# A change to a kernel

A Trainium2 kernel in Tile. Each change is traced through the code before it is run; then its result is given, and at the end why.

## The inputs

From the reference program:

~~~python
D_MODEL = 1024
BATCH = 1
SEQ = 256
DEPTH = 2
HEAD_DIM = 64
MEM_DIM = D_MODEL // 4
MEM_HEADS = MEM_DIM // HEAD_DIM
MEM_LEN = 256
FOX_DIM = D_MODEL - MEM_DIM
FOX_HEADS = FOX_DIM // HEAD_DIM
CONV_DIM = D_MODEL - MEM_DIM
CONV_WIDTH = 31
Q_BLOCK = 128
D_FF = ((8 * D_MODEL // 3 + 127) // 128) * 128
N_EXPERTS = 8
TOP_K = 2
EXPERT_FF = 7 * D_MODEL // 2
EXPERT_BLOCK = 128
N_FOX = (DEPTH + 1) // 2
N_CONV = DEPTH // 2
EPS = 1e-6
NEG_INF = -1e30
DEPTH_2 = 1
CHUNK = 64
N_DIFF_HEADS = 4
N_SB_HEADS = 8
DIFF_WIDTH = N_DIFF_HEADS * 2 * HEAD_DIM
SB_WIDTH = N_SB_HEADS * HEAD_DIM
MIX_WIDTH = DIFF_WIDTH + SB_WIDTH
IN_WIDTH = 3 * MIX_WIDTH
D_FF_2 = 4 * D_MODEL
ROPE_THETA = 10000.0
NORM_EPS = 1e-6
N_MOD = 6
_drawn_inputs = setup_inputs
def setup_inputs(seed=0):
    out = dict(first_inputs(seed))
    for name, value in second_inputs(seed + 1).items():
        if name != "x":
            out[name + "_2"] = value
    return out
def setup_inputs(seed=0):
    import zlib
    import numpy as np
    out = dict(_drawn_inputs(seed))
    spreads = {}
    factors = {'norm_mix': 3.631,
     'norm_mem': 8.0,
     'g_mq': 8.0,
     'g_mk': 8.0,
     'fox_g_q': 8.0,
     'fox_g_k': 7.895,
     'conv_b_in': 3.987,
     'conv_dw_b': 3.052,
     'conv_ln_g': 4.541,
     'conv_ln_b': 5.178,
     'ada_b_2': 3.416,
     'mix_norm_g_2': 8.0,
     'lambda_q1_2': 8.0,
     'lambda_k1_2': 8.0,
     'lambda_k2_2': 8.0,
     'diff_subln_g_2': 158.892,
     'ffn_norm_g_2': 18.603,
     'final_norm_g_2': 23.795}
    for name, (base, spread) in spreads.items():
        noise = np.random.default_rng([zlib.crc32(name.encode()), seed]).standard_normal(out[name].shape)
        drawn = base * np.exp(spread * noise) if base else spread * noise
        out[name] = __import__('jax').numpy.asarray(drawn.astype(out[name].dtype))
    for name, factor in factors.items():
        out[name] = (out[name] * factor).astype(out[name].dtype)
    return out
~~~

## The kernel

This version passes the check below. Parts that the changes do not touch are left out, as marked.

~~~python
import math
from contextlib import ExitStack
import numpy as np
import concourse.bass as bass
import concourse.tile as tile
from concourse import mybir
from concourse._compat import with_exitstack
F32 = mybir.dt.float32
F32R = mybir.dt.float32r
BF = mybir.dt.bfloat16
I32 = mybir.dt.int32
U32 = mybir.dt.uint32
# ... lines 13 to 19 left out
T = 256
# ... lines 21 to 29 left out
class Ring:
    def __init__(self, slots):
        self.slots = list(slots)
    def alloc(self, shape, dtype, name):
        pool, tag = s = self.slots.pop(0)
        self.slots.append(s)
# ... lines 36 to 38 left out
        self.slots = list(slots) + self.slots
    def drop(self, pool):
        self.slots = [s for s in self.slots if s[0] is not pool]
# ... lines 42 to 44 left out
class Stream:
    def __init__(self, nc, specs, raw, hi, lo, ahead):
        self.nc, self.specs = nc, specs
        self.raw, self.hi, self.lo, self.ahead = raw, hi, lo, ahead
        self.tiles = {}
        self.units = [(i, a) for i, s in enumerate(specs) for a in range(0, s.a, s.na)]
# ... lines 51 to 56 left out
    def issue(self, n=None):
        while self.nd < (len(self.specs) if n is None else n):
# ... lines 59 to 63 left out
            s = self.specs[self.nd]
            t = self.raw.alloc([128, s.a, s.b], F32, "wraw")
            self.rowner[self.raw.last] = self.nd
            for src, c0, c1 in s.parts:
                self.nc.sync.dma_start(t[:, :, c0:c1], src)
            self.tiles[self.nd] = t
            self.nd += 1
    def prep(self):
# ... lines 72 to 74 left out
        s = self.specs[i]
# ... lines 76 to 78 left out
        nc.scalar.activation(h, r, AF.Copy)
# ... lines 80 to 84 left out
        self.npr += 1
        if a + s.na >= s.a:
            del self.tiles[i]
            self.freed = i + 1
            self.issue()
    def run_ahead(self, n=None):
        lim = min(self.ndone + (self.ahead if n is None else n), len(self.units))
        while self.npr < lim and all(self.owner.get(r.slots[0], -1) < self.ndone for r in (self.hi, self.lo)):
            self.prep()
    def take(self, n):
        while self.npr < self.nt + n:
            self.prep()
        u = [self.pairs.pop(self.nt + j) for j in range(n)]
        self.nt += n
        return u
    def grow(self, pool, n):
        self.hi.add([(pool, f"h{i}") for i in range(n)])
        self.lo.add([(pool, f"l{i}") for i in range(n)])
    def shrink(self, pool):
        self.hi.drop(pool)
        self.lo.drop(pool)
    def clear_of(self, pool):
        assert all(self.owner.get((pool, t), -1) < self.ndone for t in
                   [f"{a}{i}" for a in "hl" for i in range(8)])
    def done(self, n):
        self.ndone += n
        self.run_ahead()
def two_blocks(tc, A, out, stop=None):
    nc = tc.nc
    top = ExitStack()
    const = top.enter_context(tc.tile_pool(name="const", bufs=1))
    keep = top.enter_context(tc.tile_pool(name="keep", bufs=1))
    ringA = top.enter_context(tc.tile_pool(name="ringA", bufs=1))
    hlA = top.enter_context(tc.tile_pool(name="hlA", bufs=1))
    psp = top.enter_context(tc.tile_pool(name="psp", bufs=1, space=PSUM))
    dram = top.enter_context(tc.tile_pool(name="dram", bufs=1, space=DRAM))
    top.enter_context(tc.manual_schedule())
    def bank(i, shape=(128, 512)):
        return psp.tile(list(shape), F32, name=f"b{i}", tag=f"b{i}", bufs=1)
    V, S, G, PE = nc.vector, nc.scalar, nc.gpsimd, nc.tensor
    def col(w, c0, n):
        v = w.rearrange("(k p) n -> p k n", p=128)
        if n == 512:
            return [Spec([(v[:, k:k + 4, c0:c0 + n], 0, n)], 4, n, 2) for k in (0, 4)]
        if n == 256:
            return [Spec([(v[:, :, c0:c0 + n], 0, n)], 8, n, 4)]
        return [Spec([(v[:, k:k + 4, c0:c0 + n], 0, n)], 4, n, 2) for k in (0, 4)]
    def rows(w, r0, n):
        return [Spec([(w[r:r + 256, :].rearrange("(c p) n -> p c n", p=128), 0, D)], 2, D, 1)
                for r in range(r0, r0 + n, 256)]
    def blocks(n):
        return [(c, min(512, n - c)) for c in range(0, n, 512)]
    specs = []
    fw = A["fox_w_in"][0]
    for c0, n in ((2304, 268), (0, 512), (512, 512), (1024, 512), (1536, 512), (2048, 256)):
        specs += col(fw, c0, n)
    specs += col(A["w_mem_kv"][0], 0, 512)
    specs += rows(A["fox_w_out"][0], 0, D)
    def ffn_blocks(width):
        b = blocks(width)
        return b[-1:] + b[:-1] if b[-1][1] < 512 else b
    def ffn_specs(gs, down, width):
        r, prev = [], None
        for c0, n in ffn_blocks(width):
            for g in gs:
                r += col(g, c0, n)
            if prev is not None:
                r += rows(down, *prev)
            prev = (c0, n)
        return r + rows(down, *prev)
    specs += ffn_specs((A["ffn_w_gate"][0], A["ffn_w_up"][0]), A["ffn_w_down"][0], FFN_W)
    cw = A["conv_w_in"][0]
    cv = cw.rearrange("(k p) n -> p k n", p=128)
    specs += col(A["w_mem_kv"][1], 0, 512)
    for c in range(6):
        if c == MQ_AT:
            specs += col(cw, 1536, 256)
        specs.append(Spec([(cv[:, :, c * 128:c * 128 + 128], 0, 128),
                           (cv[:, :, 768 + c * 128:768 + c * 128 + 128], 128, 256)], 8, 256, 4))
    co = A["conv_w_out"][0]
    specs += rows(co, 768, 256) + rows(co, 0, 768)
    prev = None
    for e in range(NE):
        for c0, n in blocks(EXP_W):
            specs += col(A["moe_w_gate"][0, e], c0, n) + col(A["moe_w_up"][0, e], c0, n)
            if prev is not None:
                specs += rows(*prev)
            prev = (A["moe_w_down"][0, e], c0, n)
    specs += rows(*prev)
    moe_end = len(specs)
    for c0 in (1536, 2048, 2560, 0, 512, 1024):
        specs += col(A["w_in_2"][0], c0, 512)
    specs += rows(A["w_out_2"][0], 512, 512) + rows(A["w_out_2"][0], 0, 512)
    specs += ffn_specs((A["w_ff1_2"][0],), A["w_ff2_2"][0], FF2_W)
    slotsA = [(ringA, f"r{i}") for i in range(4)]
    raw = Ring(slotsA)
    W = Stream(nc, specs, raw, Ring([(hlA, f"h{i}") for i in range(5)]),
               Ring([(hlA, f"l{i}") for i in range(5)]), 4)
    x_in = A["x"][0].rearrange("(b p) d -> b p d", p=128)
    h = keep.tile([128, 2, D], F32, name="h")
    growp = top.enter_context(tc.tile_pool(name="grow", bufs=2))
    def pool(es, name, bufs, side=None):
        return es.enter_context(tc.tile_pool(name=name, bufs=bufs, side=side, reuse_waits="tile"))
    def grow_load(ap, eng=None):
        g = growp.tile([128, D], F32, name="grow")
        (eng or nc.sync).dma_start(g, ap[None, :].to_broadcast([128, D]))
        return g
    nc.sync.dma_start(h[:, 0], x_in[0])
    gmix0 = grow_load(A["norm_mix"][0])
    W.issue(1)
# ... lines 195 to 202 left out
    causal = const.tile([128, 128], BF, name="causal")
    V.tensor_scalar(causal, jp, 0.0, NEG, op0=OP.is_gt, op1=OP.mult)
# ... lines 205 to 241 left out
    def param_columns():
        b = bank(7)
        PE.transpose(b[:, 0:NR], prm, ident[0:NR, 0:NR])
        S.activation(P, b[:, 0:NR], AF.Copy)
# ... lines 246 to 261 left out
        S.activation(dst, src, AF.Square, accum_out=ss)
# ... lines 263 to 267 left out
    def split(src, hi_, lo_):
        S.activation(hi_, src, AF.Copy)
        V.tensor_tensor(lo_, src, hi_.bitcast(F32), op=OP.subtract)
    def turn(src, n, th, tl, k0, tb, banks):
        for g in range(0, n, 4):
            m = min(4, n - g)
            b = bank(banks[(g // 4) % len(banks)])
            for j in range(m):
                PE.transpose(b[:, j * 128:j * 128 + 128], src[:, (g + j) * 128:(g + j) * 128 + 128], ident)
            v = b.rearrange("p (j t) -> p j t", t=128)[:, 0:m]
            sl = slice(tb * 128, tb * 128 + 128)
            split(v, th[:, k0 + g:k0 + g + m, sl], tl[:, k0 + g:k0 + g + m, sl])
    def mm3(o, xh, xl, wh, wl, first, last):
        PE.matmul(o, xh, wh, start=first, stop=False)
        PE.matmul(o, xl, wh, start=False, stop=False)
        PE.matmul(o, xh, wl, start=False, stop=last)
    def gemm_col(o, xt, n, tbs=(0, 1), outer=False):
        th, tl = xt
        nu = 8 // (4 if n == 256 else 2)
        na = 8 // nu
        def one(u, i, tb):
            wh, wl = u
            for kk in range(na):
                k = i * na + kk
                mm3(o[tb], th[:, k, tb * 128:tb * 128 + 128], tl[:, k, tb * 128:tb * 128 + 128],
                    wh[:, kk, :], wl[:, kk, :], k == 0, k == 7)
        if outer:
            us = W.take(nu)
            for tb in tbs:
                for i, u in enumerate(us):
                    one(u, i, tb)
                    if tb == tbs[-1]:
                        W.done(1)
                    yield
        else:
            for i in range(nu):
                u = W.take(1)[0]
                for tb in tbs:
                    one(u, i, tb)
                    if tb == tbs[-1]:
                        W.done(1)
                    yield
    def gemm_row(o, ht, chunks, first, last, outer=False, tbs=(0, 1)):
# ... lines 311 to 319 left out
        if outer:
            us = W.take(nch)
            for tb in tbs:
                for i, u in enumerate(us):
# ... lines 324 to 326 left out
                    yield
        else:
            for i in range(nch):
                u = W.take(1)[0]
                for tb in tbs:
# ... lines 332 to 334 left out
                    yield
    def run(g):
        for _ in g:
            pass
    class Bg:
        def __init__(self, g=None):
            self.g = g
        def pump(self, n=1):
            for _ in range(n):
                if self.g is None:
                    return
                try:
                    next(self.g)
                except StopIteration:
                    self.g = None
        def finish(self):
            while self.g is not None:
                self.pump()
# ... lines 353 to 355 left out
    def new_xt():
        return (xtp[0].tile([128, 8, T], F32R, name="xth"), xtp[0].tile([128, 8, T], F32R, name="xtl"))
# ... lines 358 to 362 left out
    def norm_turn(src, grow, xt, tb, banks):
        turn(norm_only(src, grow), 8, xt[0], xt[1], 0, tb, banks)
    def heads_stats(pss, nh):
        ss = work.tile([128, 16], F32, name="ssh")
        for i, ps in enumerate(pss):
            sq = work.tile([128, 512], F32, name="sq")
            S.activation(sq[:, 0:nh * 64], ps, AF.Square)
            V.reduce_sum(ss[:, i * nh:i * nh + nh], sq[:, 0:nh * 64].rearrange("p (h d) -> p h d", d=64),
                         axis=AX.X)
        return rstd(ss[:, 0:len(pss) * nh], len(pss) * nh, 64)
    def heads_apply(ps, r, nh, dst):
        V.tensor_tensor(dst, ps.rearrange("p (h d) -> p h d", d=64),
                        r[:, :, None].to_broadcast([128, nh, 64]), op=OP.mult)
    def run_with(g, hooks):
        i = 0
        for _ in g:
            i += 1
            if i in hooks:
                hooks[i]()
    def heads_turn(src, w, nh, gain, dst, tb, b):
        for j in range(nh):
            PE.transpose(b[0:w, j * 128:j * 128 + 128], src[:, j, 0:w], ident)
        S.activation(dst[0:w, :, tb * 128:tb * 128 + 128],
                     b[0:w].rearrange("p (j t) -> p j t", t=128)[:, 0:nh], AF.Copy, scale=gain)
    def soft_head(ap, qT, kT, vv, kd, hq, causal_mask, Lb, O, oc, vcol, rinv, ri, vw=64,
                  copy=None):
        n0 = 128 if causal_mask is not None else 256
        L = bank(Lb)
        PE.matmul(L[:, 0:n0], qT[0:kd, hq, 0:128], kT[0:kd, hq, 0:n0], start=True,
                  stop=causal_mask is None)
        if causal_mask is not None:
            PE.matmul(L[:, 0:128], identb, causal_mask, start=False, stop=True)
        PE.matmul(L[:, n0:n0 + 256], qT[0:kd, hq, 128:256], kT[0:kd, hq, 0:256], start=True,
                  stop=causal_mask is None)
        if causal_mask is not None:
            PE.matmul(L[:, n0 + 128:n0 + 256], identb, causal_mask, start=False, stop=True)
        cell = {}
        def stats():
            mx = work.tile([128, 2], F32, name="mx", bufs=3)
            V.reduce_max(mx[:, 0:1], L[:, 0:n0], axis=AX.X, negate=True)
            V.reduce_max(mx[:, 1:2], L[:, n0:n0 + 256], axis=AX.X, negate=True)
            p = cell["p"] = ap.tile([128, 512], F32, name="p", bufs=3)
            S.activation(p[:, 0:n0], L[:, 0:n0], AF.Exp, bias=mx[:, 0:1], accum_out=rinv[:, 0, ri:ri + 1])
            S.activation(p[:, n0:n0 + 256], L[:, n0:n0 + 256], AF.Exp, bias=mx[:, 1:2],
                         accum_out=rinv[:, 1, ri:ri + 1])
            return second
        def second():
            nb = n0 // 128 + 2
            b = L
            for j in range(nb):
                PE.transpose(b[:, j * 128:j * 128 + 128], cell["p"][:, j * 128:j * 128 + 128], ident)
            pT = ap.tile([128, 512], F32, name="pT")
            (copy or V.tensor_copy)(pT[:, 0:nb * 128], b[:, 0:nb * 128])
            def third():
                n = n0 // 128
# ... lines 418 to 424 stand in the diff
    def o_norm(ap, O, rinv, h0, nh, tb, w=64):
        n = nh * w
        V.reciprocal(rinv[:, tb, h0:h0 + nh], rinv[:, tb, h0:h0 + nh])
        o = ap.tile([128, 512], F32, name="on")
        V.tensor_tensor(o[:, 0:n].rearrange("p (h d) -> p h d", d=w),
                        O[tb][:, 0:n].rearrange("p (h d) -> p h d", d=w),
                        rinv[:, tb, h0:h0 + nh, None].to_broadcast([128, nh, w]), op=OP.mult)
        return o
    def mem_load(i, m):
        g = grow_load(A["norm_mem"][i])
        for tb in range(2):
            nc.sync.dma_start(m[:, tb], A["mem"][0, tb * 128:tb * 128 + 128])
        return g, [m[:, 0], m[:, 1]]
    def mem_norm(gr):
        r = []
        for m in gr[1]:
            ss = work.tile([128, 1], F32, name="ss", bufs=4)
            x = scr.tile([128, D], F32, name="xn")
            S.activation(x, m, AF.Square, accum_out=ss)
            r.append(rstd(ss, 1, D))
        for m, q in zip(gr[1], r):
            V.scalar_tensor_tensor(m, m, q, gr[0], op0=OP.mult, op1=OP.mult)
        return gr[1]
    def mem_kv(i, o, mkT, mv, ap, Tb):
        r = heads_stats([o[tb][:, 0:256] for tb in range(2)], 4)
        for tb in range(2):
            S.activation(mv[:, tb], o[tb][:, 256:512], AF.Copy)
        def apply():
            kn = [ap.tile([128, 4, 64], F32, name="kn") for tb in range(2)]
            for tb in range(2):
                heads_apply(o[tb][:, 0:256], r[:, 4 * tb:4 * tb + 4], 4, kn[tb])
            def fin():
                for tb in range(2):
                    heads_turn(kn[tb], 64, 4, pc(f"gmk{i}", n=64), mkT, tb, bank(Tb[tb]))
            return fin
        return apply
    def mq_heads(i, o, mqT, ap, Tb):
        r = heads_stats(o, 4)
        def apply():
            qn = [ap.tile([128, 4, 64], F32, name="kn") for tb in range(2)]
            for tb in range(2):
                heads_apply(o[tb], r[:, 4 * tb:4 * tb + 4], 4, qn[tb])
            def fin():
                for tb in range(2):
                    heads_turn(qn[tb], 64, 4, gsc[0:64, 1 + i:2 + i], mqT, tb, bank(Tb[tb]))
            return fin
        return apply
    def pipeline(jobs, lag, after={}):
# ... lines 473 to 491 stand in the diff
    ap = pool(ph, "att", 2)
    a1 = pool(ph, "att1", 1)
    u0 = new_xt()
# ... lines 495 to 502 stand in the diff
    mqT = a1.tile([64, 4, T], F32, name="mqT")
    mkT = a1.tile([64, 4, T], F32, name="mkT")
    mv = a1.tile([128, 2, 256], F32, name="mv")
    dwr = [ap.tile([128, 512], F32, name="p", bufs=3) for i in range(2)]
    for i in range(2):
        nc.sync.dma_start(dwr[i][0:31, 0:384], A["conv_dw"][0, :, i * 384:i * 384 + 384])
    cs = a1.tile([128, 2, 12], F32, name="cs")
    ncs = a1.tile([128, 2, 12], F32, name="ncs")
    rinv = op_.tile([128, 2, 16], F32, name="rinv", bufs=1)
    lf = a1.tile([128, 2, 12], F32, name="lf")
    lt = a1.tile([128, 2, 12], F32, name="lt")
    o = [bank(4), bank(5)]
    g = gemm_col([o[0][:, 0:268], o[1][:, 0:268]], u0, 268, outer=True)
    for i in range(4):
        next(g)
    turn(xn1, 8, u0[0], u0[1], 0, 1, [2, 3])
    run(g)
    for tb in range(2):
        V.tensor_tensor(lf[:, tb], o[tb][:, 0:12], bfx, op=OP.add)
    st_ = {}
    st_["mq"] = mq_heads(0, [o[tb][:, 12:268] for tb in range(2)], mqT, ap, (6, 7))
    V.scalar_tensor_tensor(lt, lf, -1.0, lf, op0=OP.mult, op1=OP.max)
    S.activation(lt, lt, AF.Exp, scale=-1.0)
    S.activation(lt, lt, AF.Ln, bias=onec)
    def forget():
        V.scalar_tensor_tensor(lf, lf, 0.0, lt, op0=OP.min, op1=OP.subtract)
# ... lines 529 to 541 stand in the diff
        V.tensor_copy(cs, cb[:, 0:24].rearrange("p (b h) -> p b h", b=2))
        V.tensor_scalar(ncs, cs, -1.0, None, op0=OP.mult)
    o = [bank(2), bank(3)]
    run_with(gemm_col(o, u0, 512), {2: forget, 3: columns, 7: cumulate})
    def qk_block(o, qh, kh):
        nh = qh[1] + kh[1]
        r = heads_stats(o, 8)
        qas = []
        for tb in range(2):
            qa = ap.tile([128, 8, 66], F32, name="qa")
            G.memset(qa[:, :, 64:66], 1.0)
            if qh[1]:
                G.tensor_copy(qa[:, 0:qh[1], 65], cs[:, tb, qh[0]:qh[0] + qh[1]])
            if kh[1]:
                G.tensor_copy(qa[:, qh[1]:nh, 64], ncs[:, tb, kh[0]:kh[0] + kh[1]])
            qas.append(qa)
# ... lines 558 to 568 stand in the diff
                        heads_turn(qa[:, g:g + 4], 66, 4, P[0:66, R["fgk"]:R["fgk"] + 1],
                                   kT[:, kh[0] + g - qh[1]:kh[0] + g - qh[1] + 4], tb, b)
        return apply, fin
    ap_, fin = qk_block(o, (0, 8), (0, 0))
    o = [bank(0), bank(1)]
    run_with(gemm_col(o, u0, 512), {1: lambda: st_["mq"](), 4: ap_, 8: fin})
    ap_, fin = qk_block(o, (8, 4), (0, 4))
    mx_ = mem_norm(mld)
    mT = new_xt()
    o = [bank(2), bank(3)]
    def turn_mem0(tb):
        turn(mx_[tb], 8, mT[0], mT[1], 0, tb, [4, 5])
    run_with(gemm_col(o, u0, 512), {4: ap_, 6: lambda: turn_mem0(0), 8: fin})
    ap_, fin = qk_block(o, (0, 0), (4, 8))
    OO = {}
    oT = []
    acc0 = [[], []]
    def bg0():
        ob = [bank(0), bank(1)]
        yield from gemm_col(ob, u0, 512)
        for tb in range(2):
            S.activation(vN[:, tb, 0:512], ob[tb], AF.Copy)
        obs = [bank(6)[:, 0:256], bank(7)[:, 0:256]]
        yield from gemm_col(obs, u0, 256)
        yield
        for tb in range(2):
            S.activation(vN[:, tb, 512:768], obs[tb], AF.Copy)
        ob = [bank(0), bank(1)]
        yield from gemm_col(ob, mT, 512)
        yield
        f = mem_kv(0, ob, mkT, mv, ap, (6, 7))
        yield
        f = f()
# ... lines 602 to 608 stand in the diff
        acc0[1] += [bank(6), bank(7)]
        yield from gemm_row(acc0, oT[0], [0, 1, 2, 3], True, False, outer=True)
    bg = Bg(bg0())
    bg.pump(3)
    turn_mem0(1)
    ap_()
    bg.pump(2)
    def O_of(half):
        if half not in OO:
# ... lines 618 to 649 stand in the diff
                            acc[tb][n], op=OP.add)
    def out_proj(xt, order, add, norm, turned, acc, bks, more=0):
        es = ExitStack()
        if more:
            hlB = pool(es, "hlB", 1, "right")
            W.grow(hlB, more)
        g = gemm_row(acc, xt, order, False, True, outer=True)
        for i in range(len(order)):
            next(g)
        if more:
            W.shrink(hlB)
        add(acc, 0)
        x0 = norm(0)
        for i in range(min(5, len(order))):
            next(g)
        turned(x0, 0, bks[0:2])
        run(g)
        if more:
            W.clear_of(hlB)
        es.close()
        add(acc, 1)
        x1 = norm(1)
        return lambda: turned(x1, 1, bks[2:4])
    def dump():
        for tb in range(2):
            nc.sync.dma_start(out[0, tb * 128:tb * 128 + 128], h[:, tb])
        lv.close()
        top.close()
# ... lines 678 to 685 stand in the diff
                  lambda x, tb, bk: turn(x, 8, z0[0], z0[1], 0, tb, bk), acc0, (2, 3, 4, 5))
    po.close()
    if stop == "fox":
        t1()
        return dump()
    def ffn(xt, width, gated, t1, finish, tick=lambda: None, free=lambda b: None, near_end=lambda: None):
        with ExitStack() as es:
            fp = pool(es, "ffn", 2)
            acc = [[bank(4), bank(5)], [bank(6), bank(7)]]
            prev = None
            rot = 0
            bl = ffn_blocks(width)
            def ticked(g):
                for _ in g:
                    tick()
            for fi, (c0, n) in enumerate(bl):
                gv = [bank(rot)[:, 0:n], bank(rot + 1)[:, 0:n]]
                g = gemm_col(gv, xt, n, outer=fi == 0)
                if fi == 0:
                    for i in range(2 if n == 256 else 4):
                        next(g)
                    t1()
                ticked(g)
                hn = [fp.tile([128, 512], F32, name=f"sg{tb}") for tb in range(2)]
                for tb in range(2):
                    S.activation(hn[tb][:, 0:n], gv[tb], AF.Silu if gated else AF.Relu)
                if gated:
                    r2 = (rot + 2) % 4
                    gv = [bank(r2)[:, 0:n], bank(r2 + 1)[:, 0:n]]
                    ticked(gemm_col(gv, xt, n))
                for tb in range(2):
                    V.tensor_tensor(hn[tb][:, 0:n], gv[tb], hn[tb][:, 0:n], op=OP.mult)
                free(rot if gated else 2)
                if prev is not None:
                    ticked(gemm_row(acc, prev[0], list(range(prev[1] // 128)), prev[2], False))
                ht = (fp.tile([128, 4, T], F32R, name="hth"), fp.tile([128, 4, T], F32R, name="htl"))
                for tb in range(2):
                    turn(hn[tb], n // 128, ht[0], ht[1], 0, tb, [(rot if gated else 2) + tb])
                prev = (ht, n, fi == 0)
                rot = (rot + 2) % 4 if gated else 0
            near_end()
            g = gemm_row(acc, prev[0], list(range(prev[1] // 128)), False, True, outer=True)
            for i in range(prev[1] // 128):
                next(g)
            finish(acc, 0)
            run(g)
            finish(acc, 1)
    colsA = const.tile([128, 48], F32, name="colsA")
    ad = ExitStack()
    adp = pool(ad, "ada", 2)
# ... lines 736 to 745 left out
    def ada():
        for j in range(12):
            m = adp.tile([128, 512], F32, name="adm", bufs=3)
            for k in range(8):
                t = ada_t[2 * j + k // 4][:, k % 4]
                if k == 0:
                    S.activation(m, t, AF.Copy, scale=cs2[:, 0:1])
# ... lines 753 to 759 left out
                yield
    def ada_sum(bk):
# ... lines 762 to 765 left out
        for j in js:
            m = ada_acc.pop(j)
# ... lines 768 to 774 left out
    u1 = new_xt()
# ... lines 776 to 781 left out
    def adtick():
        nt_[0] += 1
        for _ in range(2 if nt_[0] % 8 == 0 else 1):
            if len(ada_acc) < 3:
                adg.pump(1)
# ... lines 787 to 789 left out
    def adfree(bk):
        ada_sum(bk)
        left[0] -= 1
        if left[0] == 0:
# ... lines 794 to 802 left out
            S.activation(gr, b[0:8, 0:256].rearrange("p (a b) -> p a b", a=2), AF.Copy)
            for i in range(2):
                nc.sync.dma_start(gd[8 * i:8 * i + 8], gr[:, i])
    def turn_mem():
        nonlocal gmix1
        m1_["t"] = new_xt()
        for tb in range(2):
            turn(m1_["x"][tb], 8, m1_["t"][0], m1_["t"][1], 0, tb, [2 * tb, 2 * tb + 1])
# ... lines 811 to 813 left out
    if stop == "ffn":
        for tb in range(2):
            turn(xs[tb], 8, u1[0], u1[1], 0, tb, [0, 1])
# ... lines 817 to 820 left out
    mkT = cp.tile([64, 4, T], F32, name="mkT")
    mqT = cp.tile([64, 4, T], F32, name="mqT")
    mv = cp.tile([128, 2, 256], F32, name="mv")
    rinv = cp.tile([128, 2, 4], F32, name="rinv")
    om = [bank(4), bank(5)]
    run_with(gemm_col(om, m1_["t"], 512), {3: lambda: turn(xs[0], 8, u1[0], u1[1], 0, 0, [2, 3])})
    turn(xs[1], 8, u1[0], u1[1], 0, 1, [2, 3])
# ... lines 828 to 832 left out
    def diagonals(c):
        diag[c] = []
        for w in range(PT[c]):
            d = ap.tile([128, 128], F32, name="dh", bufs=33)
            S.activation(d, ident, AF.Copy, scale=dwc[:, c, w:w + 1])
            diag[c].append(d)
            yield
    def pe_taps(c):
        b = tapb
        for w, d in enumerate(diag.pop(c)):
            if w % 4 == 3:
                yield
            PE.matmul(b[:, c % 2 * T:c % 2 * T + T], d, uT[:, c, w:w + T], start=w == 0, stop=w == PT[c] - 1)
        return b
    def dve_taps(c):
        v2 = ap.tile([128, T], F32, name="v2")
        for w in range(PT[c], 31):
# ... lines 850 to 857 left out
            yield
        V.tensor_tensor(vT[:, c], vT[:, c], v2, op=OP.add)
    mix = new_xt()
    ob4 = bank(4)
    O = [ob4[:, 0:256], ob4[:, 256:512]]
    jobs = [(lambda i=i: soft_head(ap, mqT, mkT, mv, 64, i, None, 5 + i % 3, O, i * 64, i * 64, rinv, i,
                                   copy=lambda o, x: S.activation(o, x, AF.Copy)))
# ... lines 865 to 867 left out
    def conv_in(c, tick):
        b = bank(1 + c % 2)
        us = W.take(2)
        for half in range(2):
            cc = slice(half * 128, half * 128 + 128)
            ob = b[:, half * T:half * T + T]
            for i, (wh, wl) in enumerate(us):
                for kk in range(4):
                    k = i * 4 + kk
                    PE.matmul(ob, wh[:, kk, cc], th[:, k], start=k == 0, stop=False)
                    PE.matmul(ob, wh[:, kk, cc], tl[:, k], start=False, stop=False)
                    PE.matmul(ob, wl[:, kk, cc], th[:, k], start=False, stop=k == 7)
# ... lines 880 to 888 left out
    conv_in(0, lambda: dg.pump(3))
    later = mem_kv(1, om, mkT, mv, ap, (7, 4))
    for c in range(6):
# ... lines 892 to 895 left out
        def tick():
            dg.pump(3)
            dt.pump(3)
            heads.pump(1)
        if c + 1 == MQ_AT:
            o = [bank(5), bank(6)]
            for _ in gemm_col([o[0][:, 0:256], o[1][:, 0:256]], u1, 256):
                dt.pump(2)
        if c < 5:
            conv_in(c + 1, tick)
        if c + 1 == MQ_AT:
            later()
            later = mq_heads(1, [o[tb][:, 0:256] for tb in range(2)], mqT, ap, (7, 0))
# ... lines 909 to 911 left out
        if c == MQ_AT:
            later()
            mean = bank(0)
            heads = Bg(pipeline(jobs, 2))
        for _ in pe_taps(c):
            heads.pump(1)
            dt.pump(2)
# ... lines 919 to 923 left out
        if c == 4:
            heads.finish()
            on = []
            for tb in range(2):
                on.append(o_norm(ap, O, rinv, 0, 4, tb))
                dt.pump(3)
            for tb in range(2):
                turn(on[tb], 2, mix[0], mix[1], 6, tb, [5 + tb])
# ... lines 932 to 935 left out
    og.pump(2)
    PE.matmul(mean[:, 0:T], ones, vT[:, 5], start=False, stop=True)
    og.pump(1)
# ... lines 939 to 951 left out
    for tb in range(2):
# ... lines 953 to 968 left out
    zT = new_xt()
# ... lines 970 to 979 left out
    out_proj(mix, [0, 1, 2, 3, 4, 5], residual, lambda tb: norm_only(h[:, tb], gffn1, zN[:, tb]),
             lambda x, tb, bk: turn(x, 8, zT[0], zT[1], 0, tb, bk), accc, (0, 1, 2, 3), 3)()
# ... lines 982 to 994 left out
    for tb in range(2):
# ... lines 996 to 999 left out
    for tb in range(2):
# ... lines 1001 to 1008 left out
    for tb in range(2):
        V.tensor_scalar(sel[:, tb], iota[:, 0:8], mxf[:, tb, 0:1], None, op0=OP.is_equal)
        V.tensor_scalar(oh2[:, tb], iota[:, 0:8], mxf[:, tb, 1:2], None, op0=OP.is_equal)
    for tb in range(2):
# ... lines 1013 to 1025 left out
    if NC:
        ringC = pool(rb, "ringC", 1, "right")
        W.raw.add([(ringC, f"r{i}") for i in range(NC)])
        W.until_pool.append(ringC)
        W.issue()
    def gather(e, base):
        xe = (mp.tile([128, 8, 128], F32R, name="xeh"), mp.tile([128, 8, 128], F32R, name="xel"))
        p = mp.tile([128, 2, 128], F32, name="oneh")
        for tb in range(2):
# ... lines 1035 to 1044 left out
        for tb in range(2):
            PE.transpose(b[:, tb * 128:tb * 128 + 128], p[:, tb], ident)
        pt = mp.tile([128, 256], F32, name="ptok")
        S.activation(pt, b[:, 0:256], AF.Copy)
        return xe, pt
    def combine(e, acc, pt):
        y = scr.tile([128, D], F32, name="xn")
        for n in range(2):
            S.activation(y[:, n * 512:n * 512 + 512], acc[n], AF.Copy)
        i = 0
        for tb in range(2):
# ... lines 1056 to 1061 left out
    def overflow():
        cnt = m1.tile([128, 8], F32, name="cnt")
        b = bank(0)
        for tb in range(2):
# ... lines 1066 to 1075 left out
        with tc.If(most > 128):
            for e in range(NE):
                xe, pt = gather(e, 128)
                acc = [bank(4), bank(5)]
                for fi, (c0, n) in enumerate(blocks(EXP_W)):
                    gu = []
                    for gi, nm in enumerate(("moe_w_gate", "moe_w_up")):
                        ob = bank(gi)
                        v = A[nm][0, e].rearrange("(k p) n -> p k n", p=128)
                        for k in range(0, 8, 2):
                            w = wt2()
                            nc.sync.dma_start(w, v[:, k:k + 2, c0:c0 + n])
                            for kk in range(2):
                                for part in range(2):
                                    PE.matmul(ob, xe[part][:, k + kk].bitcast(F32), w[:, kk],
                                              start=k + kk + part == 0, stop=k + kk + part == 8)
                        gu.append(ob)
# ... lines 1093 to 1096 left out
                    turn(sg, 4, ht[0], ht[1], 0, 0, [2])
                    for c in range(4):
                        w = wt2()
                        nc.sync.dma_start(w, A["moe_w_down"][0, e, c0 + c * 128:c0 + c * 128 + 128].rearrange(
# ... lines 1101 to 1111 left out
    for e in range(NE):
        xe = xes[e][0]
        for fi, (c0, n) in enumerate(bl):
            rot = 2 * ((e * len(bl) + fi) % 2)
            gb, ub = bank(rot), bank(rot + 1)
            run(gemm_col([gb], xe, n, tbs=(0,)))
            sg = mp.tile([128, 512], F32, name="sg")
            S.activation(sg, gb, AF.Silu)
            run(gemm_col([ub], xe, n, tbs=(0,)))
            V.tensor_tensor(sg, ub, sg, op=OP.mult)
            if prev is not None:
                pe_, pacc, pht, pfi = prev
                run(gemm_row([pacc], pht, list(range(4)), pfi == 0, pfi == len(bl) - 1, tbs=(0,)))
                if pfi == len(bl) - 1:
                    combine(pe_, pacc, xes.pop(pe_)[1])
# ... lines 1127 to 1129 left out
            turn(sg, 4, ht[0], ht[1], 0, 0, [rot])
# ... lines 1131 to 1134 left out
    run(gemm_row([pacc], pht, list(range(4)), False, True, tbs=(0,)))
    combine(pe_, pacc, xes.pop(pe_)[1])
# ... lines 1137 to 1142 left out
    for i, nm in enumerate(("mixg", "ffng")):
# ... lines 1144 to 1167 left out
    u2 = new_xt()
    xn0 = mod_norm(0)
    xn1 = mod_norm(1)
    mod_turn(0, xn0, u2, 0, [0, 1])
# ... lines 1172 to 1175 left out
    for i, nm in enumerate(("lambda_q1_2", "lambda_k1_2", "lambda_q2_2", "lambda_k2_2")):
# ... lines 1177 to 1202 left out
    def plain(o, tb, dst, scale):
        q = ap.tile([128, 512], F32, name="nat")
        S.activation(q, o, AF.Copy, scale=scale)
        def fin(bks):
            for g in range(2):
                heads_turn(q.rearrange("p (h d) -> p h d", d=64)[:, g * 4:g * 4 + 4], 64, 4, 1.0,
                           dst[:, g * 4:g * 4 + 4], tb, bank(bks[g]))
        return fin
    o = [bank(4), bank(5)]
    g = gemm_col(o, u2, 512, outer=True)
    for i in range(4):
        next(g)
    mod_turn(0, xn1, u2, 1, [2, 3])
    run(g)
    lq = [plain(o[tb], tb, sqT, 0.125) for tb in range(2)]
    o = [bank(2), bank(3)]
    run_with(gemm_col(o, u2, 512), {3: lambda: lq[0]([6, 7]), 5: lambda: lq[1]([6, 7])})
    lk = [plain(o[tb], tb, skT, 1.0) for tb in range(2)]
    o = [bank(0), bank(1)]
    run_with(gemm_col(o, u2, 512), {3: lambda: lk[0]([6, 7]), 5: lambda: lk[1]([6, 7])})
    for tb in range(2):
        S.activation(sv[:, tb], o[tb], AF.Copy)
    def rotate(i, ob):
        for tb in range(2):
            pv = ob[tb].rearrange("p (h d) -> p h d", d=64)
# ... lines 1228 to 1235 left out
            yield
    def turn_diff(i, dst, bk):
        for tb in range(2):
            for g in range(2):
                heads_turn(dqk[i][:, tb].rearrange("p (h d) -> p h d", d=64)[:, g * 4:g * 4 + 4], 64, 4,
                           0.125 if i == 0 else 1.0, dst[:, g * 4:g * 4 + 4], tb, bank(bk[g]))
                yield
    dT = [None, None]
    def bg2():
        obq = [bank(6), bank(7)]
        yield from gemm_col(obq, u2, 512)
        ob = [bank(0), bank(1)]
        g = gemm_col(ob, u2, 512)
        next(g)
        yield
        r = rotate(0, obq)
        for _ in range(2):
            next(g)
            next(r)
            yield
        yield from g
        yield
        yield from rotate(1, ob)
        for i, nm in enumerate(("qa", "ka")):
            dT[i] = sp_.tile([64, 8, T], F32, name=nm, bufs=1)
            yield from turn_diff(i, dT[i], (0, 1))
    bg = Bg(bg2())
    mix2 = new_xt()
    O = []
    for g in range(2):
        Z, A1 = [], []
        for i in range(4):
# ... lines 1268 to 1274 left out
            Z.append(z)
            bg.pump(1)
# ... lines 1277 to 1279 left out
            A1.append(t)
        SPt = []
        for i in range(4):
# ... lines 1283 to 1285 left out
            SPt.append(s_)
            bg.pump(1)
        for i in range(4):
# ... lines 1289 to 1292 left out
            bg.pump(1)
            S.activation(A1[i], z[:, 0:384], AF.Exp)
        if g == 0:
            O = [bank(6), bank(7)]
        for i in range(4):
            hh = 4 * g + i
            c = slice(hh * 64, hh * 64 + 64)
            PE.matmul(O[0][:, c], A1[i][:, 0:128], sv[:, 0, c], start=True, stop=True)
            PE.matmul(O[1][:, c], A1[i][:, 128:256], sv[:, 0, c], start=True, stop=False)
            PE.matmul(O[1][:, c], A1[i][:, 256:384], sv[:, 1, c], start=False, stop=True)
    bg.finish()
    os_ = [ap.tile([128, 512], F32, name="on") for tb in range(2)]
    for tb in range(2):
        S.activation(os_[tb], O[tb], AF.Copy)
    acc2 = [[], []]
    sbg = []
    def bg3():
        ob = [bank(0), bank(1)]
        yield from gemm_col(ob, u2, 512)
        yield
        for tb in range(2):
            S.activation(dv[:, tb], ob[tb], AF.Copy)
            yield
        acc2[0] = [bank(0), bank(1)]
        g = gemm_row(acc2, mix2, [4, 5, 6, 7], True, False, outer=True)
        sbg.append(g)
        for _ in range(4):
            next(g)
            yield
    bg = Bg(bg3())
    O2 = []
    def diff_job(hh):
        ps_, Ls = [], []
        def first():
            for m in range(2):
# ... lines 1328 to 1333 left out
                Ls.append(L)
        def stats():
            sm = work.tile([128, 2, 2], F32, name="sm2", bufs=3)
            for m in range(2):
# ... lines 1338 to 1344 left out
                ps_.append(p)
# ... lines 1346 to 1368 left out
    for i in range(6):
        if i < 4:
            dj[i][0]()
            bg.pump(1)
            sms[i] = dj[i][1]()
        if i == 0:
            for tb in range(2):
                bg.pump(1)
                turn(os_[tb], 4, mix2[0], mix2[1], 4, tb, [6 + tb])
            O2 += [bank(6), bank(7)]
        bg.pump(1)
        if 0 <= i - 1 < 4:
            dj[i - 1][2](sms[i - 1])
            bg.pump(1)
            wts[i - 1] = dj[i - 1][3]()
            bg.pump(1)
        if 0 <= i - 2 < 4:
            dj[i - 2][4](wts[i - 2])
            bg.pump(1)
    bg.finish()
    acc2[1] = [bank(2), bank(3)]
    od = []
    for tb in range(2):
# ... lines 1392 to 1395 left out
        od.append(rstd(ss[:, 0:4], 4, 128))
    for tb in range(2):
        o_ = ap.tile([128, 512], F32, name="on")
        ov = o_.rearrange("p (h d) -> p h d", d=128)
        V.tensor_tensor(ov, O2[tb].rearrange("p (h d) -> p h d", d=128),
                        od[tb][:, :, None].to_broadcast([128, 4, 128]), op=OP.mult)
        V.tensor_tensor(ov, ov, subg[:, None, :].to_broadcast([128, 4, 128]), op=OP.mult)
        od[tb] = o_
    run(sbg[0])
    for tb in range(2):
        turn(od[tb], 4, mix2[0], mix2[1], 0, tb, [4 + tb])
# ... lines 1407 to 1428 left out
    f2 = new_xt()
# ... lines 1430 to 1452 left out
_INS = ['x', 'mem', 'norm_mix', 'norm_mem', 'norm_ffn', 'w_mem_kv', 'g_mq', 'g_mk', 'fox_w_in', 'fox_b_f',
# ... lines 1454 to 1458 left out
def kernel(**inputs):
# ... lines 1460 to 1462 left out
    from concourse import mybir as _mybir
    from concourse.bass_utils import run_bass_kernel_spmd as _run
# ... lines 1465 to 1476 left out
~~~

## The check

Each version is built for the chip and then run in the instruction-level simulator with its race detector on. The run must end, and the outputs must be finite and agree with the reference within bounds. A version can fail by a data race, a semaphore race, a deadlock, NaN or inf, wrong values, a read of memory that it has not written, or a refusal by the build. The simulator fills memory that was never written with NaN and refuses most reads of bytes that still belong to an earlier tile. Tile gives a tile its slot at its first write; tiles of one tag take their slots in the order in which the code first writes them, while other ready work may be reordered; a deadlock over slots is found when the kernel is built.

## Change 1, to the kernel above

~~~diff
--- before.py
+++ after.py
@@ -418,7 +418,7 @@
                 for tb, js in ((0, range(n)), (1, range(n, n + 2))):
                     js = list(js)
                     for i, j in enumerate(js):
-                        PE.matmul(O[tb][:, oc:oc + vw], pT[:, j * 128:j * 128 + 128],
+                        PE.matmul((O() if callable(O) else O)[tb][:, oc:oc + vw], pT[:, j * 128:j * 128 + 128],
                                   vv[:, j - js[0], vcol:vcol + vw], start=i == 0, stop=i == len(js) - 1)
             return third
         return stats
@@ -473,19 +473,19 @@
         q2, q3 = [], []
         n = len(jobs)
         for i in range(n + lag + 1):
+            if 0 <= i - lag < n:
+                q3.append(q2.pop(0)())
+            if 0 <= i - lag - 1 < n:
+                q3.pop(0)()
+                if i - lag - 1 in after:
+                    after[i - lag - 1]()
             if i < n:
                 st = jobs[i]()
                 yield
                 q2.append(st())
+            else:
                 yield
-            if 0 <= i - lag < n:
-                q3.append(q2.pop(0)())
-                yield
-            if 0 <= i - lag - 1 < n:
-                q3.pop(0)()
-                if i - lag - 1 in after:
-                    after[i - lag - 1]()
-                yield
+            yield
     po = ExitStack()
     op_ = pool(po, "atto", 2)
     ph = ExitStack()
@@ -495,8 +495,8 @@
     mld = mem_load(0, a1.tile([128, 2, D], F32, name="memn"))
     xn0 = norm_only(h[:, 0], gmix0)
     W.run_ahead(2)
+    turn(xn0, 8, u0[0], u0[1], 0, 0, [0, 1])
     xn1 = norm_only(h[:, 1], gmix0)
-    turn(xn0, 8, u0[0], u0[1], 0, 0, [0, 1])
     qT = a1.tile([66, 12, T], F32, name="qT")
     kT = a1.tile([66, 12, T], F32, name="kT")
     vN = a1.tile([128, 2, 768], F32, name="vN")
@@ -529,13 +529,13 @@
         st_["mq"] = st_["mq"]()
     def columns():
         param_columns()
-        b = bank(5)
+        b = bank(6)
         for c in range(6):
             PE.transpose(b[:, c * 32:c * 32 + 31], dwr[c // 3][0:31, c % 3 * 128:c % 3 * 128 + 128],
                          ident[0:31, 0:31])
         S.activation(dwc, b[:, 0:192].rearrange("p (c w) -> p c w", w=32)[:, :, 0:31], AF.Copy)
     def cumulate():
-        cb = bank(4)
+        cb = bank(7)
         PE.matmul(cb[:, 0:12], utri, lf[:, 0], start=True, stop=True)
         PE.matmul(cb[:, 12:24], ones, lf[:, 0], start=True, stop=False)
         PE.matmul(cb[:, 12:24], utri, lf[:, 1], start=False, stop=True)
@@ -558,11 +558,11 @@
         def apply():
             for tb in range(2):
                 heads_apply(o[tb], r[:, 8 * tb:8 * tb + 8], 8, qas[tb][:, :, 0:64])
-        def fin():
+        def fin(bks=(6, 7)):
             for tb in range(2):
                 qa = qas[tb]
                 for g in range(0, nh, 4):
-                    b = bank(6 + (g // 4) % 2)
+                    b = bank(bks[(g // 4) % 2])
                     if g < qh[1]:
                         heads_turn(qa[:, g:g + 4], 66, 4, gsc[0:66, 0:1], qT[:, qh[0] + g:qh[0] + g + 4], tb, b)
                     else:
@@ -602,7 +602,7 @@
         yield
         yield
         f()
-        while len(oT) < 3:
+        while not oT:
             yield
         yield
         acc0[0] += [bank(0), bank(1)]
@@ -618,32 +618,33 @@
             OO[half] = [bank(4), bank(5)]
         return OO[half]
     def fox_job(i):
-        return lambda: soft_head(ap, qT, kT, vN, 66, i, causal, 2 + i % 2, O_of(i // 8), (i % 8) * 64,
+        return lambda: soft_head(ap, qT, kT, vN, 66, i, causal, 2 + i % 2, lambda: O_of(i // 8), (i % 8) * 64,
                                  i * 64, rinv, i)
     def mem_job(i):
-        return lambda: soft_head(ap, mqT, mkT, mv, 64, i, None, 2 + i % 2, O_of(1), (4 + i) * 64,
+        return lambda: soft_head(ap, mqT, mkT, mv, 64, i, None, 2 + i % 2, lambda: O_of(1), (4 + i) * 64,
                                  i * 64, rinv, 12 + i)
     jobs = [fox_job(i) for i in range(12)] + [mem_job(i) for i in range(4)]
-    j1 = jobs[1]
+    j2 = jobs[2]
     def with_turns():
-        x = j1()
-        fin()
+        x = j2()
+        fin((4, 5))
         return x
-    jobs[1] = with_turns
+    jobs[2] = with_turns
     on = {}
     def half0():
         for tb in range(2):
             on[tb] = o_norm(op_, OO[0], rinv, 0, 8, tb)
-    def half0_turn(tb):
-        if tb == 0:
-            oT.append(new_xt())
-        turn(on[tb], 4, oT[0][0], oT[0][1], 0, tb, [6 + tb])
-        oT.append(tb)
-    for i, _ in enumerate(pipeline(jobs, 1, {7: half0, 9: lambda: half0_turn(0), 10: lambda: half0_turn(1)})):
-        if i % 4 in (0, 2):
+    def half0_turn():
+        oT.append(new_xt())
+        for tb in range(2):
+            turn(on[tb], 4, oT[0][0], oT[0][1], 0, tb, [6 + tb])
+    for i, _ in enumerate(pipeline(jobs, 1, {7: half0, 8: half0_turn})):
+        if i % 2 == 0 or i // 2 % 3 != 2 or i >= 24:
             bg.pump(1)
+    oT = oT[0]
+    for tb in range(2):
+        on[tb] = o_norm(op_, OO[1], rinv, 8, 8, tb)
     bg.finish()
-    oT = oT[0]
     def residual(acc, tb):
         for n in range(2):
             V.tensor_tensor(h[:, tb, n * 512:n * 512 + 512], h[:, tb, n * 512:n * 512 + 512],
@@ -678,8 +679,6 @@
     ph.close()
     z0 = new_xt()
     gffn0 = grow_load(A["norm_ffn"][0])
-    for tb in range(2):
-        on[tb] = o_norm(op_, OO[1], rinv, 8, 8, tb)
     for tb in range(2):
         turn(on[tb], 4, oT[0], oT[1], 4, tb, [2 + tb])
     t1 = out_proj(oT, [4, 5, 6, 7], residual, lambda tb: norm_only(h[:, tb], gffn0),
~~~

### Trace

1. The diff, in order:
- `soft_head` third stage: `O` may be callable, so the `O_of` call moves from job issue to the third stage.
- `pipeline`: second and third stages now precede `jobs[i]()`, with two yields per trip.
- Prologue: `turn(xn0...)` moves before the second `norm_only`, banks 0 and 1.
- `columns` goes from bank 5 to 6, `cumulate` from bank 4 to 7.
- `fin(bks)`: banks become a parameter, default 6 and 7.
- `bg0`: `while len(oT) < 3` becomes `while not oT`.
- Jobs: lambdas for O; `fin((4, 5))` attached to job 2; half turn in one callback at 8; a new pump rule.
- `on[tb] = o_norm(op_, OO[1]...)` moves before `bg.finish()`, as does `oT = oT[0]`.

2. Prologue. `turn(xn0...)` reads only `xn0` and `ident`, and writes `u0` block 0. `norm_only(h[:, 1])` needs neither. Swapping them changes engine order only, and closes on those operands.

3. `columns` and `cumulate`. `param_columns` puts its transpose in b7 and an ACTIVATE reads it. `columns` then writes b6, 31 of each 32 columns within 0 to 191, read into `dwc`. `cumulate` at hook 7 takes b7 anew after that read; its columns 0 to 23 are copied to `cs`. `st_["mq"]` takes b6 and b7 only at hook 1 of the next gemm. Each holder has its last access before the next first write, so no cycle forms here.

4. The pipeline by hand, n = 16, lag = 1, range(18).
- i=0: job0 (L0 in b2), yield, stats0, yield. `q2=[second0]`.
- i=1: second0 runs, `q3=[third0]`; job1 (L1 in b3), yield, stats1, yield.
- i=2: second1 runs, `q3=[third0, third1]`. `i - lag - 1` is 0, so `q3.pop(0)()` runs third0. Then `jobs[2]()`.
- i=10: second9, third8, `after[8]`, job10.
- i=17: third15, then the else yield and the last yield.
L0 in b2 is transposed into and copied out by second0 at i=1, before job2 takes b2. `pT` has two slots: second2 takes that of pT0 at i=3, and third0 read it at i=2. `p` has three slots. These rotations hold.

5. When is O taken? third0 at i=2 evaluates `(O() if callable(O) else O)[tb]`, which calls `O_of(0)`: `OO[half] = [bank(4), bank(5)]`. The matmuls of third0 write those tiles, columns 0 to 63. So b4 and b5 are given to `OO[0]` in the first half of trip 2.

6. What does `jobs[2]` do next? `with_turns` runs `j2()` and then `fin((4, 5))`. This `fin` is from `qk_block(o, (0, 0), (4, 8))`: nh = 8, g = 0 and 4, `b = bank(bks[(g // 4) % 2])`, so for each tb a new tile of tag b4 and a new one of tag b5. Every `bank` tile has `bufs=1`. Can the new b4 tile be given its slot? The old b4 tile is `OO[0][0]`. It is still written by third1 to third7 (`oc` = 64 to 448) and read by `o_norm(op_, OO[0], rinv, 0, 8, tb)` in `half0`, `after[7]`, at i=9. Its release depends on all these accessors.

7. Could other ready work move and break the wait? third4 to third7 need heads 4 to 7, whose logits matmul reads `kT[0:kd, hq, ...]`. `kT` heads 4 to 11 are written only by `heads_turn` in this `fin`, through the banks just asked for. Hence: fin's transposes need b4; b4 needs `OO[0]` finished; `OO[0]` needs heads 4 to 7; those need `kT` from fin. This is a data cycle and not merely a queue order. Tiles of one tag are first written in code order, and third0's write precedes fin's, so the slots cannot be given the other way round.

8. Might the deferral place `OO[0]` after `fin`? That would need third0 after `jobs[2]()` in trip 2. The rewritten `pipeline` has the `i - lag - 1` block above the `if i < n:` block. No earlier call to `O_of` exists; `mem_job` and `fox_job` hold lambdas only. The cycle stands.

9. Pump counting, for `mkT`. `bg0` yields: 8 (512 columns), 4 (256), 1, 8 (mem), 1, 1 after `mem_kv`, then `f = f()`, 2, then `f()`. So `f()`, which writes `mkT`, runs in pump 26. Before the loop there are 3 + 2 = 5 pumps. Job 12 is called after yield indices 0 to 23. Pumped are 12 even ones and the odd ones except 5, 11, 17, 23, which is 8; the sum is 20. Total: 25. Job 12 then reads `mkT` before the line that writes it has been traced. That is a second fault, of never-written memory, one pump short.

10. `oT`. `half0_turn` appends and turns both blocks in one call with no yield between, so `while not oT` cannot see a half-filled pair. By the loop's end the pumps are 5 + 18 + 14 = 37, past the call that evaluates `oT[0]`, so rebinding `oT` before `bg.finish()` does not alter that argument.

11. `o_norm` on `OO[1]` runs after third15 and reads finished sums; `rinv` and `op_` stay open across `ph.close()`. That hunk closes.

12. Weighing. The slot cycle on b4 and b5 at trip 2 holds on every schedule and is found when the slots are assigned at build. The early `mkT` read would otherwise show as a read of unwritten bytes in the simulator, which is later than the build. The forecast is a deadlock over PSUM bank slots, with the unwritten read ranked second.

Verdict before the run: it deadlocks (chance of passing: 3 in 100).

### Result

The version deadlocked.

~~~text
DeadlockException: Deadlock detected!
Tile wraw_937 (needed by I-938, InstDMACopy from kernel.py::68) is waiting for a slot of tag 'r0' of pool 'ringA' (bufs=1); all of that tag's slots are held by wraw_607.
Tile b4_844 (needed by I-845, InstMatmult from kernel.py::384) is waiting for a slot of tag 'b4' (without tag= or offset=, a tile's tag is its name) of pool 'psp' (bufs=1); all of that tag's slots are held by b4_834.
If the tiles on a line above must be live at the same time, raise bufs= for their tag or give some of them another tag.
  line 1472, in kernel: with _tile.TileContext(nc) as tc:
~~~

## Trying a fix

Steps 5 to 7 found it: b4_844, wanted by I-845 at line 384, is `fin((4, 5))`'s tile; its holder b4_834 is `OO[0][0]`. `fin` must precede third0, so job 1 has to carry it. Step 9's missing 26th pump, for `mkT`, is supplied too.

~~~diff
--- before.py
+++ after.py
@@ -625,10 +625,10 @@
                                  i * 64, rinv, 12 + i)
     jobs = [fox_job(i) for i in range(12)] + [mem_job(i) for i in range(4)]
-    j2 = jobs[2]
+    j1 = jobs[1]
     def with_turns():
-        x = j2()
+        x = j1()
         fin((4, 5))
         return x
-    jobs[2] = with_turns
+    jobs[1] = with_turns
     on = {}
     def half0():
@@ -640,5 +640,5 @@
             turn(on[tb], 4, oT[0][0], oT[0][1], 0, tb, [6 + tb])
     for i, _ in enumerate(pipeline(jobs, 1, {7: half0, 8: half0_turn})):
-        if i % 2 == 0 or i // 2 % 3 != 2 or i >= 24:
+        if i % 2 == 0 or i // 2 % 3 != 2 or i >= 23:
             bg.pump(1)
     oT = oT[0]
~~~

Trip 1 runs no third stage, so `fin` finishes with b4 and b5 before `OO[0]` takes them in trip 2. Index 23 now pumps: 5 + 21 = 26 before job 12, so `mkT` is written. Its b6 and b7 come after `half0_turn` in trip 10 and before `acc0` at pump 27. `vN` is met exactly, with 9 pumps before third0. Left-out lines remain the risk; a pass is likely. Chance of passing: 88 in 100.

The patched version passed the check.

The run confirms that the two mends together pass the check; it was not run on a chip. The patch cures the slot cycle and gives up only `fin`'s place on job 2. "job 1 has to carry it" is too strong: job 2 could keep `fin((0, 1))`, since pump 9 copies b0 and b1 out and pump 14 takes them next. By the count, `bg.pump(3)` for `bg.pump(2)` would also supply the 26th pump. Neither alternative was run.

## Why change 1 failed

The rule comes from the check's description: a tile gets its slot at its first write, and tiles of one tag are first written in code order. With `bufs=1` the later tile waits for every use of the earlier one, so no such use may depend on the later tile. Before the change, `fin` used `bank(6 + (g // 4) % 2)` and O used banks 4 and 5, so the two shared no tag.

On a chip. The build stops while the instructions are being ordered, so no program exists and nothing reaches a chip.

The trace in hindsight. The forecast was right, by the real cause. Steps 5 to 8 decided it, and they hold. The deadlock settles the b4 wait; it settles nothing about step 9, because the build stopped first.

Step 9's second fault was never run alone. The patched version pumps at index 23 as well, so its pass does not show what the missing pump would have done.

To carry over. When a change moves the first write of a tile, or moves a tile onto another's tag, list the first writes of each affected tag in code order. Then check that no use of an earlier tile for whose slot a later tile waits depends on that later tile.
